# Later placement of the first branch's inverse RMS between ScalarE and VectorE, finer waits before the index matmuls, and a re-split of the last selection rounds

A Trainium2 kernel in raw Bass, reviewed for correctness before it was run.

## The reference

~~~python
import math
import jax, jax.numpy as jnp
from jax import lax
import numpy as np
D_MODEL = 1024
BATCH = 1
SEQ = 1024
DEPTH = 1
DEC_BATCH = 1
DEC_SEQ = 64
PAST_LEN = 512
CHUNK = 64
Q_BLOCK = 128
D_LRU = 1024
N_LRU_HEADS = 8
LRU_HEAD = D_LRU // N_LRU_HEADS
CONV_W = 4
LRU_C = 8.0
N_HEADS = 8
N_KV_HEADS = 2
HEAD_DIM = 128
GROUP = N_HEADS // N_KV_HEADS
D_ATT = N_HEADS * HEAD_DIM
KV_DIM = N_KV_HEADS * HEAD_DIM
N_IDX_HEADS = 8
IDX_DIM = 64
TOPK_MAX = 256
D_MIX = D_LRU + D_ATT
IN_SPLITS = (D_LRU, D_LRU, D_ATT, KV_DIM, KV_DIM, D_ATT, N_IDX_HEADS * IDX_DIM, IDX_DIM, N_IDX_HEADS)
IN_OFFSETS = (1024, 2048, 3072, 3328, 3584, 4608, 5120, 5184)
D_IN = 5192
EPS = 1e-6
kernel_name = "hybrid_rglru_dsa_stream_step"
def rms_norm(x, g):
    xf = x.astype(jnp.float32)
    y = xf * lax.rsqrt(jnp.mean(xf * xf, axis=-1, keepdims=True) + EPS)
    return (y * g.astype(jnp.float32)).astype(x.dtype)
def causal_conv(u, buf, w, b):
    T = u.shape[1]
    up = jnp.concatenate([buf.astype(u.dtype), u], axis=1)
    y = b
    for j in range(CONV_W):
        y = y + up[:, j:j + T] * w[j]
    return y, up[:, -(CONV_W - 1):]
def _lru_combine(left, right):
    a1, b1 = left
    a2, b2 = right
    return a1 * a2, a2 * b1 + b2
def rg_lru(u, h0, w_r, b_r, w_i, b_i, lam, reset_first):
    B, T, _ = u.shape
    uf = u.astype(jnp.float32)
    uh = uf.reshape(B, T, N_LRU_HEADS, LRU_HEAD)
    r = jax.nn.sigmoid(jnp.einsum('bthi,hij->bthj', uh, w_r.astype(jnp.float32)) + b_r.astype(jnp.float32)).reshape(B, T, D_LRU)
    gi = jax.nn.sigmoid(jnp.einsum('bthi,hij->bthj', uh, w_i.astype(jnp.float32)) + b_i.astype(jnp.float32)).reshape(B, T, D_LRU)
    log_a = -LRU_C * r * jax.nn.softplus(-lam.astype(jnp.float32))
    a = jnp.exp(log_a)
    mult = jnp.sqrt(-jnp.expm1(2.0 * log_a))
    if reset_first:
        mult = mult.at[:, 0].set(1.0)
    bterm = mult * gi * uf
    a_cum, b_cum = lax.associative_scan(_lru_combine, (a, bterm), axis=1)
    h = b_cum + a_cum * h0.astype(jnp.float32)[:, None]
    return h, h[:, -1]
def dsa_block(q, iq, iw, q_pos, k_all, v_all, ik_all, topk):
    B, Tq = q.shape[0], q.shape[1]
    L = k_all.shape[1]
    neg = jnp.finfo(jnp.float32).min
    key_pos = jnp.arange(L)
    adm = (key_pos[None, :] // CHUNK) <= (q_pos[:, None] // CHUNK)
    s = jnp.einsum('bthd,bsd->bths', iq.astype(jnp.float32), ik_all.astype(jnp.float32))
    score = jnp.einsum('bths,bth->bts', jax.nn.relu(s), iw.astype(jnp.float32))
    score = jnp.where(adm[None], score, neg)
    _, idx = lax.top_k(score, topk)
    valid = (idx // CHUNK) <= (q_pos[None, :, None] // CHUNK)
    kg = jax.vmap(lambda kk, ii: kk[ii])(k_all, idx)
    vg = jax.vmap(lambda vv, ii: vv[ii])(v_all, idx)
    qg = q.reshape(B, Tq, N_KV_HEADS, GROUP, HEAD_DIM).astype(jnp.float32)
    logits = jnp.einsum('bthgd,btkhd->bthgk', qg, kg.astype(jnp.float32)) * (HEAD_DIM ** -0.5)
    logits = jnp.where(valid[:, :, None, None, :], logits, neg)
    p = jax.nn.softmax(logits, axis=-1)
    o = jnp.einsum('bthgk,btkhd->bthgd', p, vg.astype(jnp.float32))
    return o.reshape(B, Tq, D_ATT)
def layer(x, c, conv_buf, h0, k_past, v_past, ik_past, pos0, reset_first,
          w_mod, b_mod, g_norm, w_in, conv_w, conv_b, w_r, b_r, w_i, b_i,
          lru_lambda, g_a, g_b, w_out):
    B, T, _ = x.shape
    dt = x.dtype
    mod = jax.nn.silu(c) @ w_mod + b_mod
    shift, scale, gate = jnp.split(mod, 3, axis=-1)
    hn = rms_norm(x, g_norm) * (1.0 + scale[:, None]) + shift[:, None]
    u = hn @ w_in
    xa, za, q, k, v, zb, iq, ik, iw = jnp.split(u, IN_OFFSETS, axis=-1)
    xa_c, conv_new = causal_conv(xa, conv_buf, conv_w, conv_b)
    h, h_last = rg_lru(xa_c, h0, w_r, b_r, w_i, b_i, lru_lambda, reset_first)
    ya = rms_norm(h.astype(dt), g_a) * jax.nn.silu(za)
    q = q.reshape(B, T, N_HEADS, HEAD_DIM)
    k = k.reshape(B, T, N_KV_HEADS, HEAD_DIM)
    v = v.reshape(B, T, N_KV_HEADS, HEAD_DIM)
    iq = iq.reshape(B, T, N_IDX_HEADS, IDX_DIM)
    iw = iw * ((N_IDX_HEADS * IDX_DIM) ** -0.5)
    k_all = jnp.concatenate([k_past.astype(dt), k], axis=1)
    v_all = jnp.concatenate([v_past.astype(dt), v], axis=1)
    ik_all = jnp.concatenate([ik_past.astype(dt), ik], axis=1)
    L = k_all.shape[1]
    topk = min(TOPK_MAX, L // 4)
    q_pos = pos0 + jnp.arange(T)
    if T >= Q_BLOCK and T % Q_BLOCK == 0:
        nblk = T // Q_BLOCK
        def to_blocks(a):
            return jnp.moveaxis(a.reshape((B, nblk, Q_BLOCK) + a.shape[2:]), 1, 0)
        ob = lax.map(lambda a: dsa_block(a[0], a[1], a[2], a[3], k_all, v_all, ik_all, topk),
                     (to_blocks(q), to_blocks(iq), to_blocks(iw), q_pos.reshape(nblk, Q_BLOCK)))
        ob = jnp.moveaxis(ob, 0, 1).reshape(B, T, D_ATT)
    else:
        ob = dsa_block(q, iq, iw, q_pos, k_all, v_all, ik_all, topk)
    yb = rms_norm(ob.astype(dt), g_b) * jax.nn.silu(zb)
    y = jnp.concatenate([ya, yb], axis=-1) @ w_out
    x_out = x + gate[:, None] * y
    return x_out, k, v, ik, h_last.astype(dt), conv_new
def setup_inputs(seed: int = 0) -> dict:
    key = jax.random.key(seed)
    ks = jax.random.split(key, 24)
    f32 = jnp.float32
    nrm = lambda k, s, sc: jax.random.normal(k, s, f32) * sc
    u = jax.random.uniform(ks[20], (DEPTH, D_LRU), f32, 0.9, 0.999)
    p = u ** (1.0 / LRU_C)
    lru_lambda = jnp.log(p) - jnp.log1p(-p)
    return {
        "x_prompt": nrm(ks[0], (BATCH, SEQ, D_MODEL), 1.0),
        "x_sample": nrm(ks[1], (DEC_BATCH, DEC_SEQ, D_MODEL), 1.0),
        "c_prompt": nrm(ks[2], (BATCH, D_MODEL), 1.0),
        "c_sample": nrm(ks[3], (DEC_BATCH, D_MODEL), 1.0),
        "cache_k": nrm(ks[4], (DEPTH, DEC_BATCH, PAST_LEN, N_KV_HEADS, HEAD_DIM), 1.0),
        "cache_v": nrm(ks[5], (DEPTH, DEC_BATCH, PAST_LEN, N_KV_HEADS, HEAD_DIM), 1.0),
        "cache_idx_k": nrm(ks[6], (DEPTH, DEC_BATCH, PAST_LEN, IDX_DIM), 1.0),
        "state_lru_h": nrm(ks[7], (DEPTH, DEC_BATCH, D_LRU), 0.5),
        "state_conv": nrm(ks[8], (DEPTH, DEC_BATCH, CONV_W - 1, D_LRU), 1.0),
        "w_mod": nrm(ks[9], (DEPTH, D_MODEL, 3 * D_MODEL), 0.5 * D_MODEL ** -0.5),
        "b_mod": nrm(ks[10], (DEPTH, 3 * D_MODEL), 0.02),
        "g_norm": 1.0 + nrm(ks[11], (DEPTH, D_MODEL), 0.02),
        "w_in": nrm(ks[12], (DEPTH, D_MODEL, D_IN), D_MODEL ** -0.5),
        "conv_w": nrm(ks[13], (DEPTH, CONV_W, D_LRU), CONV_W ** -0.5),
        "conv_b": nrm(ks[14], (DEPTH, D_LRU), 0.02),
        "w_r": nrm(ks[15], (DEPTH, N_LRU_HEADS, LRU_HEAD, LRU_HEAD), LRU_HEAD ** -0.5),
        "b_r": nrm(ks[16], (DEPTH, N_LRU_HEADS, LRU_HEAD), 0.02),
        "w_i": nrm(ks[17], (DEPTH, N_LRU_HEADS, LRU_HEAD, LRU_HEAD), LRU_HEAD ** -0.5),
        "b_i": nrm(ks[18], (DEPTH, N_LRU_HEADS, LRU_HEAD), 0.02),
        "lru_lambda": lru_lambda,
        "g_a": 1.0 + nrm(ks[19], (DEPTH, D_LRU), 0.02),
        "g_b": 1.0 + nrm(ks[21], (DEPTH, D_ATT), 0.02),
        "w_out": nrm(ks[22], (DEPTH, D_MIX, D_MODEL), D_MIX ** -0.5),
        "g_final": 1.0 + nrm(ks[23], (D_MODEL,), 0.02),
    }
def reference(x_prompt, x_sample, c_prompt, c_sample, cache_k, cache_v, cache_idx_k,
              state_lru_h, state_conv, w_mod, b_mod, g_norm, w_in, conv_w, conv_b,
              w_r, b_r, w_i, b_i, lru_lambda, g_a, g_b, w_out, g_final):
    dt = x_prompt.dtype
    Bp = x_prompt.shape[0]
    past_len = cache_k.shape[2]
    xp, xs = x_prompt, x_sample
    kp_l, vp_l, ikp_l, hp_l, cp_l = [], [], [], [], []
    ks_l, vs_l, iks_l, hs_l, cs_l = [], [], [], [], []
    for l in range(DEPTH):
        w = (w_mod[l], b_mod[l], g_norm[l], w_in[l], conv_w[l], conv_b[l], w_r[l], b_r[l],
             w_i[l], b_i[l], lru_lambda[l], g_a[l], g_b[l], w_out[l])
        xp, kp, vp, ikp, hp, cp = layer(
            xp, c_prompt,
            jnp.zeros((Bp, CONV_W - 1, D_LRU), dt), jnp.zeros((Bp, D_LRU), dt),
            jnp.zeros((Bp, 0, N_KV_HEADS, HEAD_DIM), dt), jnp.zeros((Bp, 0, N_KV_HEADS, HEAD_DIM), dt),
            jnp.zeros((Bp, 0, IDX_DIM), dt), 0, True, *w)
        xs, ks_, vs, iks, hs, cs = layer(
            xs, c_sample, state_conv[l], state_lru_h[l], cache_k[l], cache_v[l], cache_idx_k[l],
            past_len, False, *w)
        kp_l.append(kp); vp_l.append(vp); ikp_l.append(ikp); hp_l.append(hp); cp_l.append(cp)
        ks_l.append(ks_); vs_l.append(vs); iks_l.append(iks); hs_l.append(hs); cs_l.append(cs)
    y_prompt = rms_norm(xp, g_final)
    y_sample = rms_norm(xs, g_final)
    return (y_prompt, y_sample,
            jnp.stack(kp_l), jnp.stack(vp_l), jnp.stack(ikp_l), jnp.stack(hp_l), jnp.stack(cp_l),
            jnp.stack(ks_l), jnp.stack(vs_l), jnp.stack(iks_l), jnp.stack(hs_l), jnp.stack(cs_l))
_drawn_inputs = setup_inputs
def setup_inputs(seed=0):
    import zlib
    import numpy as np
    out = dict(_drawn_inputs(seed))
    spreads = {}
    factors = {'g_norm': 2.771, 'b_r': 8.0, 'b_i': 7.042, 'g_a': 8.0, 'g_b': 8.0, 'g_final': 2.902}
    for name, (base, spread) in spreads.items():
        noise = np.random.default_rng([zlib.crc32(name.encode()), seed]).standard_normal(out[name].shape)
        drawn = base * np.exp(spread * noise) if base else spread * noise
        out[name] = __import__('jax').numpy.asarray(drawn.astype(out[name].dtype))
    for name, factor in factors.items():
        out[name] = (out[name] * factor).astype(out[name].dtype)
    return out
~~~

## The kernel before

This version passed the check below.

Parts that the change does not touch are left out, as marked.

~~~python
import concourse.bass as bass
import concourse.mybir as mybir
import numpy as np
from concourse.alu_op_type import AluOpType as ALU
F32 = mybir.dt.float32
F32R = mybir.dt.float32r
BF16 = mybir.dt.bfloat16
ACT = mybir.ActivationFunctionType
AX = mybir.AxisListType
P = 128
D = 1024
KT = D // P
T_PROMPT = 1024
T_SAMPLE = 64
S0 = T_PROMPT + 4
TP = S0 + T_SAMPLE
NCH = 3
CH = TP // NCH
CHUNK = 64
PAST = 512
NKEY = T_PROMPT + PAST + T_SAMPLE
NH, NKV, GROUP = 8, 2, 4
IDX = 64
TOPK_P, TOPK_S = 256, 144
EPS = 1e-6
NEG = -3.4028234663852886e38
TAKEN = -3.0e38
BIAS = -1.0e30
SM_SCALE = P ** -0.5
IW_SCALE = (NH * IDX) ** -0.5
NT = 9
ROUND_ONE_TILES = (7, 6, 5, 4, 3, 2)
XA, ZA, QQ, KK, VV, ZB, IQ, IK = 0, 1024, 2048, 3072, 3328, 3584, 4608, 5120
V_SHIFT, V_SCALE, V_GATE, V_GN, V_CW, V_CB, V_LAM, V_BR, V_BI, V_GA, V_GB, V_H0, V_SC, V_DECAY, NVEC = (
    0, 8, 16, 24, 32, 64, 72, 80, 88, 96, 104, 112, 120, 144, 160)
J_IQ, J_Q, J_K, J_V, J_LRU, J_ZB, J_END = 1, 5, 13, 15, 17, 33, 41
S_LRU, S_ZB = 17, 49
SETS_PER_STEP = 4
# ... lines 39 to 45 left out
        return [(0, n)]
    return [(0, n // 2), (n // 2, n - n // 2)]
def score_at(i):
    if i == NT - 1:
        return sum(P * (t + 1) for t in range(2, 8))
    return sum(P * (t + 1) for t in range(2, i))
def bias_at(i):
    return sum(P * (t + 1) for t in range(min(i, NT - 1)))
SCORES = score_at(NT - 1) + PAST + T_SAMPLE
BIASES = bias_at(NT - 1) + PAST + T_SAMPLE
INDEX_TILES = (7, 6, 5, 4, 3, 2, 8)
POOL_TILES = (3, 8)
def index_units():
    parts = [[(i, h, p) for i in INDEX_TILES if (i in POOL_TILES) == pool for h in range(NH)
              for p in range(len(pieces_of(i)))] for pool in (False, True)]
    spread = [((n + 0.5) / len(part), unit) for part in parts for n, unit in enumerate(part)]
    return [unit for _, unit in sorted(spread)]
INDEX_UNITS = index_units()
def units_before(u):
    pool = INDEX_UNITS[u][0] in POOL_TILES
    return sum((i in POOL_TILES) == pool for i, _, _ in INDEX_UNITS[:u])
POOL_UNITS = sum(i in POOL_TILES for i, _, _ in INDEX_UNITS)
DVE_UNITS = len(INDEX_UNITS) - POOL_UNITS
Q_INSIDE = 2
Q_STEPS = [(b, c, k) for b in range(Q_INSIDE) for c in range(NCH) for k in range(KT)]
def q_step_after(u):
    return Q_STEPS[u // 2] if u % 2 and u // 2 < len(Q_STEPS) else None
PASSES = [(i, g) for i in (2, 8, 3, 4, 5, 6, 7, 1, 0) for g in range(NKV)]
SMALL_PASS = PASSES.index((1, 0))
def key_tiles(i):
    k0, n = keys_of(i)
    return [(k0 + P * t, min(P, n - P * t)) for t in range((n + P - 1) // P)]
OUT_ORDER = [(0, 0), (1, 0), (2, 0), (3, 0), (0, 1), (1, 1)]
for _t in range(4, NT):
    OUT_ORDER += [(_t, 0), (_t - 2, 1)]
OUT_ORDER += [(NT - 2, 1), (NT - 1, 1)]
WO_PASS = 4
INSIDE = 2
FILL_AFTER = {SMALL_PASS: 1, SMALL_PASS + 1: 2, SMALL_PASS + 2: 2, SMALL_PASS + 3: 4}
FILL_BEFORE = {SMALL_PASS + 1: 1, SMALL_PASS + 2: 3}
def attention_order():
    steps = [("head", u) for u in range(GROUP)] + [("turn", 0)]
    x = fills = 0
    def fill(n):
        nonlocal fills
        for _ in range(min(n, INSIDE * KT - fills)):
            steps.append(("fill", fills))
            fills += 1
            if fills % KT == 0:
                steps.append(("take", fills // KT - 1))
                steps.append(("prep", INSIDE + fills // KT - 1))
    for a, (i, g) in enumerate(PASSES):
        kts = len(key_tiles(i))
        more = a + 1 < len(PASSES)
        heads = [("head", u) for u in range(GROUP * (a + 1), GROUP * (a + 2))] if more else []
        at_once = -(-GROUP // max(1, kts - 2))
        for t in range(kts):
            last = t == kts - 1
            if last:
                steps += heads
                heads = []
                fill(FILL_BEFORE.get(a, 0))
            if more or not last:
                steps.append(("turn", x + 1))
                if a == SMALL_PASS - 1 and last:
                    steps.append(("prep", 0))
                if a == SMALL_PASS and last:
                    steps.append(("prep", 1))
            steps.append(("mix", x))
            x += 1
            steps += heads[:at_once]
            heads = heads[at_once:]
            fill(FILL_AFTER.get(a, 0))
        if not more:
            fill(INSIDE * KT)
        steps.append(("out", a))
    return steps
TURNS = [(a, t) for a, (i, g) in enumerate(PASSES) for t in range(len(key_tiles(i)))]
MOD_CHUNKS = 8
MOD_CH = 2 * D // MOD_CHUNKS
DVE_CHUNKS = (3, 4)
PE_CHUNKS = tuple(m for m in range(MOD_CHUNKS) if m not in DVE_CHUNKS)
DVE_COLS = slice(MOD_CH * DVE_CHUNKS[0], MOD_CH * (DVE_CHUNKS[-1] + 1))
EARLY_TILES = (0, 1, 2, 3)
LATE_TILES = (4, 5, 6, 7, 8)
POOL_LOW = (2, 5)
SHARED_ROUNDS = TOPK_S // 8
Q_ROUNDS = 12
TOPK_ROUNDS = TOPK_P // 8
LAST_ROUNDS = 1
FIRST_TILES = (7, 6)
FIRST_ROUNDS = (7, 7, 7, 6, 6, 6)
FIRST_SELECTION = 1 + max(units_before(u) for u, (i, _, _) in enumerate(INDEX_UNITS) if i in FIRST_TILES)
BEFORE_LRU = (ROUND_ONE_TILES, (5, 4, 3, 2))
EARLY = (5, 4, 3, 2)
LATE = ((7, 6), (7, 6, 3, 2))
PER_STEP = 2 * (len(EARLY) + sum(len(tiles) for tiles in LATE))
def build(nc, a):
    def sem(name):
        return nc.alloc_semaphore(name)
    base = (nc.sbuf_base + 31) // 32 * 32
    def at(name, shape, dt, off):
        return nc.alloc_sbuf_tensor_at(name, shape, dt, offset=off)
    def nbytes(shape, dt):
        n = 2 if dt == BF16 else 4
        for s in shape[1:]:
            n *= s
        return (n + 31) // 32 * 32
    class Zone:
        def __init__(self, start):
            self.start = self.end = start
        def take(self, name, shape, dt):
            t = at(name, shape, dt, self.end)
            self.end += nbytes(shape, dt)
            assert self.end <= nc.sbuf_usable_end, (name, self.end)
            return t
    keep = Zone(base)
    ident = keep.take("ident", [P, P], F32)
    ones = keep.take("ones", [P, P], F32)
    vec = keep.take("vec", [P, NVEC], F32)
    mod = keep.take("mod", [P, 16, 2], F32)
    shiftscale = keep.take("shiftscale", [P, KT, 2], F32)
    gate_cols = keep.take("gate_cols", [P, KT, 2], F32)
    silc = keep.take("silc", [P, KT, 2], F32)
    craw = keep.take("craw", [P, 2, KT], F32)
    conv_cols = keep.take("conv_cols", [P, NVEC // 8], F32)
    gate_cols_now = keep.take("gate_cols_now", [P, NVEC // 8], F32)
    soft = keep.take("soft", [P, 4, KT], F32)
    ssq = keep.take("ssq", [P, 3, NT], F32)
    norm_v = keep.take("norm_v", [P, NT], F32)
    norm_q = keep.take("norm_q", [P, NT], F32)
    norm_t = keep.take("norm_t", [P, NT], F32)
    rstd = keep.take("rstd", [P, 3, NT], F32)
    iw = keep.take("iw", [P, NT, NH], F32)
    small = keep.take("small", [P, 4, 8], F32)
# ... lines 181 to 284 left out
    ps = nc.alloc_psum_tensor("ps", [P, 8, 512], F32)
    q_s = nc.dram_tensor("q_scratch", [NH, P, TP], F32, kind="Internal").ap()
    k_s = nc.dram_tensor("k_scratch", [NKV, P, TP], F32, kind="Internal").ap()
    zb_s = nc.dram_tensor("zb_scratch", [NH, P, TP], F32, kind="Internal").ap()
    y_s = nc.dram_tensor("y_scratch", [2, KT, P, TP], F32, kind="Internal").ap()
# ... lines 290 to 335 left out
    ik_parts = sem("ik_parts")
    iq_done = sem("iq_done")
    iw_done = sem("iw_done")
    ik_out = sem("ik_out")
# ... lines 340 to 371 left out
    ssa_ready = sem("ssa_ready")
    ssa_read = sem("ssa_read")
    gate_ready = sem("gate_ready")
    gate_read = sem("gate_read")
# ... lines 376 to 431 left out
    with block:
# ... lines 433 to 813 left out
        def _(act):
# ... lines 815 to 817 left out
            def square_x(i):
# ... lines 819 to 822 left out
                nc.scalar.activation(stage[0:n, i % 2, 0:D], x_in[0:n, i, :], ACT.Square,
                                     accum_out=ssq[0:n, 0, i:i + 1]).then_inc(sq_done, 1)
            def root(n, rows_=P, cols=slice(0, NT)):
                act.wait_ge(rs_step, 6 * n + 1)
                nc.scalar.activation(norm_q[0:rows_, cols], norm_v[0:rows_, cols], ACT.Sqrt).then_inc(rs_sqrt, 1)
# ... lines 828 to 834 left out
            for i in EARLY_TILES:
                square_x(i)
            root(0, P, slice(0, len(EARLY_TILES)))
            square_x(4)
            for i in range(4):
                square_x(5 + i)
                read_turned(i)
            root(1, P, slice(len(EARLY_TILES), NT))
            act.wait_ge(vec_done, 1)
            nc.scalar.activation(soft[:, 0, :], vec[:, V_LAM:V_LAM + 8], ACT.Abs).then_inc(soft_act, 1)
# ... lines 845 to 878 left out
            for m in range(4):
# ... lines 880 to 882 left out
                if m >= 2:
                    act.wait_ge(iq_done, 4 * (m - 1))
                read_set(j, stage[:, j % 2, :], ACT.Copy)
                split_w(j % 2, (j + 2) // 2 + 1, 3 * j + 3)
            for u, (i, h, p_) in enumerate(INDEX_UNITS):
# ... lines 888 to 901 left out
                if k == KT - 1:
                    j = J_Q + b
                    act.wait_ge(set_ready, 3 * j + c + 1)
                    act.wait_ge(iq_done, 16)
                    nc.scalar.activation(stage[:, j % 2, CH * c:CH * (c + 1)], ps[:, 3 * (j % 2) + c, 0:CH],
                                         ACT.Copy).then_inc(set_read, 1)
# ... lines 908 to 993 left out
                act.wait_ge(decays, i * 2 + 1)
                act.wait_ge(hsq_step, i * 2 + 1)
                nc.scalar.activation(mult[:, :], decay_t[:, :], ACT.Square).then_inc(decays, 1)
                if not last:
                    first_tap(i + 1)
                act.wait_ge(mult_sq, i + 1)
                nc.scalar.activation(mult[:, :], mult[:, :], ACT.Sqrt).then_inc(mult_done, 1)
                if not last:
                    round_conv(i + 1)
            def read_zb(m, s):
                slot = (J_ZB + m) % 2
                act.wait_ge(staged[slot], 16 * (m // 2) + 80)
                read_set(s, stage[:, slot, :], ACT.Silu)
            with act.Fori(0, 7) as i:
                lru_step(i, False)
            lru_step(7, True)
            def split_q(p_):
                i, g = PASSES[p_]
                rows_ = tile_at(i)[1]
                heads = slice(GROUP * g, GROUP * (g + 1))
                act.wait_ge(q_in[g], 16 * (p_ // 2 + 1))
                if p_ >= 2:
                    act.wait_ge(qk_ready, GROUP * (p_ - 1))
                nc.scalar.activation(q_hi[:, heads, 0:rows_], q_raw[:, heads, 0:rows_], ACT.Copy).then_inc(q_hi_done, 1)
            def probs_of(u):
                if u >= GROUP * SMALL_PASS:
                    return probs_c[:, u % 8, :]
                return probs_a[:, u % 8, :] if u % 8 < 4 else probs_b[:, u % 8 - 4, :]
            def exponentials(n):
                i, g = PASSES[n // GROUP]
                rows_, keys = tile_at(i)[1], keys_of(i)[1]
                w = probs_of(n)[0:rows_, 0:keys]
                act.wait_ge(max_neg, n + 1)
                nc.scalar.activation(w, w, ACT.Exp, bias=small[0:rows_, 1, n % 8:n % 8 + 1], scale=SM_SCALE,
                                     accum_out=small[0:rows_, 2, n % 8:n % 8 + 1]).then_inc(exp_done, 1)
                p_ = n // GROUP
                if n % GROUP == GROUP - 1 and p_ + 1 < len(PASSES):
                    split_q(p_ + 1)
                k = p_ - WO_PASS
                if n % GROUP == GROUP - 1 and 0 <= k < KT:
                    act.wait_ge(wo_in[k % 2], 16 * (k // 2 + 1))
                    nc.scalar.activation(woa_hi[:, k, :], wo_raw[:, k % 2, :], ACT.Copy).then_inc(wo_hi_done, 1)
            read_set.parity = (S_ZB + 1) % 2
            for m in range(1, KT - 1):
                if J_ZB + 2 + m < J_END:
                    split_w((J_ZB + m) % 2, (J_ZB + 2 + m) // 2 + 1, 3 * (S_ZB + m) + 3)
                read_zb(m, S_ZB + m)
                if m == 3:
                    act.wait_ge(v_in, 48)
                    nc.scalar.activation(v_hi[:, 0:12, :], v_raw[:, 0:12, :], ACT.Copy).then_inc(v_hi_done, 1)
                    nc.scalar.activation(v_hi[0:T_SAMPLE, 12, :], v_raw[0:T_SAMPLE, 12, :], ACT.Copy).then_inc(v_hi_done, 1)
                if m == 4:
                    act.wait_ge(ssa_ready, 1)
                    nc.scalar.activation(ssq[:, 1, 0:8], ps[:, 6, 0:16:2], ACT.Copy).then_inc(ssa_read, 1)
                    nc.scalar.activation(ssq[0:T_SAMPLE, 1, 8:9], ps[0:T_SAMPLE, 6, 16:17], ACT.Copy).then_inc(ssa_read, 1)
                    act.wait_ge(lasts_ready, 1)
                    nc.scalar.activation(lasts_t[:, :], ps[0:64, 7, 0:P], ACT.Copy).then_inc(lasts_read, 1)
                if m == 5:
                    act.wait_ge(k_in, 64)
                    for g in range(NKV):
                        act.wait_ge(ck_t, g + 1)
                        nc.scalar.activation(k_raw[:, g, T_PROMPT:T_PROMPT + PAST], ps[:, 6 + g, :], ACT.Copy).then_inc(ck_read, 1)
                    act.wait_ge(ck_read, 2)
                    nc.scalar.activation(k_hi[:, :, :], k_raw[:, :, :], ACT.Copy).then_inc(k_hi_done, 1)
                if m == 6:
                    split_q(0)
                    root(2)
            slot = (J_ZB + 7) % 2
            act.wait_ge(staged[slot], 16 * 3 + 80)
            for c in range(NCH):
                if c == NCH - 1:
                    for n in range(GROUP):
                        exponentials(n)
                act.wait_ge(set_ready, 3 * (S_ZB + 7) + c + 1)
                nc.scalar.activation(stage[:, slot, CH * c:CH * (c + 1)], ps[:, 3 * ((S_ZB + 7) % 2) + c, 0:CH],
                                     ACT.Silu).then_inc(set_read, 1)
            def split_y(e):
                rows_ = tile_at(OUT_ORDER[e][0])[1]
                act.wait_ge(y_in[e % 2], 16 * (e // 2 + 1))
                if e >= 2:
                    act.wait_ge(proj_ready, e - 1)
                else:
                    act.wait_ge(turned, TURNS_UPTO[SMALL_PASS - 1])
                nc.scalar.activation(y_hi[:, e % 2, :, 0:rows_], y_raw[:, e % 2, :, 0:rows_], ACT.Copy).then_inc(y_hi_done, 1)
            due = []
            for kind, n in attention_order():
                if kind == "head" and n >= GROUP:
                    for u in due:
                        exponentials(u)
                    due = [n]
                elif kind == "turn":
                    p_, t = TURNS[n]
                    if due and due[0] // GROUP == p_:
                        exponentials(due.pop())
                    i = PASSES[p_][0]
                    rows_, kr = tile_at(i)[1], key_tiles(i)[t][1]
                    act.wait_ge(turned, n + 1)
                    if n >= 2:
                        act.wait_ge(mixed, n - 1)
                    nc.scalar.activation(pt_hi[0:kr, n % 2, 0:GROUP * rows_], ps[0:kr, 4 + n % 2, 0:GROUP * rows_],
                                         ACT.Copy).then_inc(pt_hi_done, 1)
                    for u in due:
                        exponentials(u)
# ... lines 1097 to 1114 left out
            for k in range(KT, KT + 4):
                split_wob(k)
            root(3)
            read_gate_rows(0)
            for k in range(KT + 4, 2 * KT):
# ... lines 1120 to 1125 left out
            for t in range(NT):
                rows_ = tile_at(t)[1]
                act.wait_ge(out_step, 3 * t + 3)
                nc.scalar.activation(acc[t % 3][0:rows_, :], y_fin[0:rows_, t % 2, :], ACT.Square,
                                     accum_out=ssq[0:rows_, 0, t:t + 1]).then_inc(fin_sq, 1)
                root(4 + t, rows_, slice(t, t + 1))
                for _ in range(2):
                    if e < 2 * NT:
# ... lines 1134 to 1136 left out
        def _(pe):
# ... lines 1138 to 1195 left out
                    x.then_inc(set_ready, 1)
                project.parity = 1 - project.parity
            project.parity = 0
            pe.wait_ge(mod_step, 1)
            pe.wait_ge(w_lo_done, 2)
            for k in range(KT):
                if k in POOL_LOW:
                    pe.wait_ge(h_lo_pool, POOL_LOW.index(k) + 1)
                else:
                    pe.wait_ge(h_lo_done, k + 1 - sum(q < k for q in POOL_LOW))
                for j in range(2):
                    width = (72, P)[j]
                    for c in range(NCH):
                        cols = slice(CH * c, CH * (c + 1))
                        x = split3(k, w_hi[:, j, k, 0:width], w_lo[:, j, k, 0:width], h_hi[:, k, cols], h_lo[:, k, cols],
                                   ps[0:width, 3 * j + c, 0:CH], k == 0, k == KT - 1)
                        if k == KT - 1:
                            x.then_inc(set_ready, 1)
            pe.wait_ge(cik_in, 16)
            pe.wait_ge(mod_step, 1)
            for t in range(4):
                x = nc.tensor.transpose(ps[0:IDX, 6, P * t:P * (t + 1)], cache_ik[:, t, :], ident[:, :])
            x.then_inc(cik_t, 1)
            pe.wait_ge(set_read, 3)
            pe.wait_ge(vec_done, 1)
            for i in range(NT):
                t0, n = tile_at(i)
                if i == 5:
                    pe.wait_ge(ik_read, 1)
                c = 72 * (i if i < 5 else i - 5)
                x = nc.tensor.transpose(ps[0:n, 7, c:c + 72], stage[0:72, 0, t0:t0 + n], ident[0:72, 0:72])
                if i in (4, NT - 1):
                    x.then_inc(ik_t, 1)
            for m in range(1, 4):
                j = J_IQ + m
                project(j, j, j % 2)
            pe.wait_ge(iq_done, 16)
            pe.wait_ge(ik_parts, 12)
            pe.wait_ge(ik_read, 2)
            for u, (i, h, p_) in enumerate(INDEX_UNITS):
                t0, rows_ = tile_at(i)
                off, n = pieces_of(i)[p_]
                k0 = keys_of(i)[0] + off
                if u >= 2:
                    pe.wait_ge(relu_done, u - 1)
                out = ps[0:rows_, 6 + u % 2, 0:n]
                nc.tensor.matmul(out, iq_parts[:, h, t0:t0 + rows_], ik_hi[:, k0:k0 + n], start=True, stop=False)
                nc.tensor.matmul(out, iq_parts[:, h, t0:t0 + rows_], ik_lo[:, k0:k0 + n], start=False,
                                 stop=True).then_inc(index_ready, 1)
                if q_step_after(u):
                    b, c, k = q_step_after(u)
                    j, cols = J_Q + b, slice(CH * c, CH * (c + 1))
                    if k == 0:
                        pe.wait_ge(w_lo_done, j + 1)
                        pe.wait_ge(set_read, 3 * j + c + 1 - 6)
                    x = split3(k, w_hi[:, j % 2, k, :], w_lo[:, j % 2, k, :], h_hi[:, k, cols], h_lo[:, k, cols],
                               ps[:, 3 * (j % 2) + c, 0:CH], k == 0, k == KT - 1)
                    if k == KT - 1:
                        x.then_inc(set_ready, 1)
            project.parity = J_Q % 2
            with pe.Fori(1, 4) as i:
                for u in range(2):
                    project(i * 2 + (J_Q + u), i * 2 + (J_Q + u), (J_Q + u) % 2)
            def turn_rows(m):
                slot = (J_K + m) % 2
                pe.wait_ge(set_read, 3 * (J_K + m) + 3)
                for part, tiles in enumerate((range(0, 4), range(4, 8), (8,))):
                    bank = (6, 7, 6)[part]
                    if part < 2:
                        if m >= 1:
                            pe.wait_ge(kv_read, 3 * m)
                        else:
                            pe.wait_ge(relu_done, len(INDEX_UNITS))
                    else:
                        pe.wait_ge(kv_read, 3 * m + 1)
                    for q, i in enumerate(tiles):
                        t0, n = tile_at(i)
                        x = nc.tensor.transpose(ps[0:n, bank, P * q:P * (q + 1)], stage[:, slot, t0:t0 + n], ident[:, :])
                    x.then_inc(kv_t, 1)
            for m in range(4):
# ... lines 1276 to 1318 left out
            for g in range(NKV):
                pe.wait_ge(ssa_read if g == 0 else lasts_read, 2 if g == 0 else 1)
                for t in range(4):
                    x = nc.tensor.transpose(ps[:, 6 + g, P * t:P * (t + 1)], cache_k_rows[:, t, P * g:P * (g + 1)], ident[:, :])
# ... lines 1323 to 1454 left out
        def _(dve):
            V = nc.vector
            V.memset(ssq[:, :, :], 1.0).then_inc(init_done, 1)
            dve.wait_ge(vec_t, 1)
            V.tensor_copy(vec[:, 0:V_DECAY], ps[:, 5, 0:V_DECAY]).then_inc(vec_done, 1)
            dve.wait_ge(vec_done, 1)
            def inv_rms(n, src, dst, rows_=P, cols=slice(0, NT)):
                v, q, t = norm_v[0:rows_, cols], norm_q[0:rows_, cols], norm_t[0:rows_, cols]
                src, dst = src[0:rows_, cols], dst[0:rows_, cols]
# ... lines 1464 to 1479 left out
            def diag_x(i):
                V.tensor_scalar(x_diags[:, i, :], ident[:, :], rstd[:, 0, i:i + 1], None, ALU.mult).then_inc(x_diag, 1)
            dve.wait_ge(const_done, 3)
            read_mod(0)
            read_mod(1)
            dve.wait_ge(sq_done, len(EARLY_TILES))
            inv_rms(0, ssq[:, 0, :], rstd[:, 0, :], P, slice(0, len(EARLY_TILES)))
            for i in EARLY_TILES:
                diag_x(i)
            dve.wait_ge(sq_done, NT)
            inv_rms(1, ssq[:, 0, :], rstd[:, 0, :], P, slice(len(EARLY_TILES), NT))
            for i in LATE_TILES:
                diag_x(i)
# ... lines 1493 to 1561 left out
            for m in range(4):
                j = J_IQ + m
                src = stage[:, j % 2, :]
                dve.wait_ge(set_read, 3 * j + 3)
                V.tensor_copy(iq_parts[lower, 2 * m, :], src[lower]).then_inc(iq_done, 1)
                V.tensor_copy(iq_parts[upper, 2 * m + 1, :], src[upper]).then_inc(iq_done, 1)
                dve.wait_ge(iq_done, 4 * m + 2)
                V.tensor_tensor(iq_parts[upper, 2 * m, :], src[lower], f32(iq_parts[lower, 2 * m, :]),
                                ALU.subtract).then_inc(iq_done, 1)
                V.tensor_tensor(iq_parts[lower, 2 * m + 1, :], src[upper], f32(iq_parts[upper, 2 * m + 1, :]),
                                ALU.subtract).then_inc(iq_done, 1)
            def mask(i):
                end = score_at(i) + P * (i + 1)
# ... lines 1575 to 1663 left out
                V.scalar_tensor_tensor(y_a[:, :], hidden[:, :], col(V_GA, i), silu_z[:, :], ALU.mult, ALU.mult).then_inc(lru, 1)
                done = 2 * len(EARLY)
                for tiles in LATE:
                    select_round(tiles, i * PER_STEP + (n_select + done))
                    done += 2 * len(tiles)
            other_taps(0)
            for tiles in BEFORE_LRU:
                select_round(tiles, n_select)
                n_select += 2 * len(tiles)
            with dve.Fori(0, 7) as i:
                lru_step(i, False)
            lru_step(7, True)
            n_select += PER_STEP * KT
            dve.wait_ge(gate_ready, KT)
            V.tensor_tensor(gate_cols[:, :, :], ps[:, 7, 0:16].rearrange("p (m b) -> p m b", b=2),
                            vec[:, V_GATE:V_GATE + 8].unsqueeze(2).broadcast_to([P, 8, 2]), ALU.add).then_inc(gate_read, 1)
            with dve.Fori(0, SHARED_ROUNDS - Q_ROUNDS) as i:
                select_round((8,), i * 2 + n_select)
            n_select += 2 * (SHARED_ROUNDS - Q_ROUNDS)
            left = {i: TOPK_ROUNDS - Q_ROUNDS - FIRST_ROUNDS.count(i) - sum(i in tiles for tiles in BEFORE_LRU)
                    - KT * sum(i in tiles for tiles in (EARLY, *LATE)) for i in ROUND_ONE_TILES}
            def rounds_left(keep):
                n = n_select
                while max(left.values()) > keep:
                    tiles = tuple(i for i in ROUND_ONE_TILES if left[i])
                    rounds = min(min(left[i] for i in tiles), max(left.values()) - keep)
                    with dve.Fori(0, rounds) as i:
                        select_round(tiles, i * (2 * len(tiles)) + n)
                    n += 2 * len(tiles) * rounds
                    for i in tiles:
                        left[i] -= rounds
                return n
            n_select = rounds_left(LAST_ROUNDS)
            dve.wait_ge(k_hi_done, 1)
            V.tensor_tensor(k_lo[:, 1, :], k_raw[:, 1, :], f32(k_hi[:, 1, :]), ALU.subtract).then_inc(k_lo_dve, 1)
            n_select = rounds_left(0)
            dve.wait_ge(ssa_read, 2)
            inv_rms(2, ssq[:, 1, :], rstd[:, 1, :])
            dve.wait_ge(kv_out[0], 64)
            dve.wait_ge(kv_out[1], 64)
            dve.wait_ge(ya_out, 129)
            dve.wait_ge(select, n_select)
            n0 = bias_at(2)
            V.memset(bias[:, 0:n0], 0.0).then_inc(bias_done, 1)
            dve.wait_ge(bias_done, 1)
            for i in (0, 1):
                end = bias_at(i) + P * (i + 1)
                V.memset(bias[0:CHUNK, end - CHUNK:end], BIAS).then_inc(bias_done, 1)
            V.tensor_scalar(bias[:, n0:bias_at(8)], scores[:, 0:score_at(8)], TAKEN, BIAS,
                            ALU.not_equal, ALU.mult).then_inc(bias_done, 1)
            V.tensor_scalar(bias[0:T_SAMPLE, bias_at(8):], scores[0:T_SAMPLE, score_at(8):], TAKEN, BIAS,
                            ALU.not_equal, ALU.mult).then_inc(bias_done, 1)
            dve.wait_ge(bias_done, 5)
            def probs_of(u):
                if u >= GROUP * SMALL_PASS:
                    return probs_c[:, u % 8, :]
                return probs_a[:, u % 8, :] if u % 8 < 4 else probs_b[:, u % 8 - 4, :]
            def diag_of(u):
                return diag_a[:, u % 8, :] if u % 8 < 4 else diag_b[:, u % 8 - 4, :]
            def invert(u):
                r = tile_at(PASSES[u // GROUP][0])[1]
                dve.wait_ge(exp_done, u + 1)
                V.reciprocal(small[0:r, 3, u % 8:u % 8 + 1], small[0:r, 2, u % 8:u % 8 + 1]).then_inc(inv_done, 1)
                dve.wait_ge(inv_done, u + 1)
                V.tensor_scalar(diag_of(u)[0:r, 0:r], ident[0:r, 0:r], small[0:r, 3, u % 8:u % 8 + 1], None,
                                ALU.mult).then_inc(diag_ready, 1)
            def scale_first(t):
                e = OUT_ORDER.index((t, 0))
                r = slice(0, tile_at(t)[1])
                dve.wait_ge(proj_ready, e + 1)
                if t >= 3:
                    dve.wait_ge(fin_sq, t - 2)
                V.tensor_scalar(acc[t % 3][r, :], banks(e, r), rstd[r, 1, t:t + 1], None, ALU.mult).then_inc(a_scaled, 1)
            def banks(e, r):
                b = 2 if e < INSIDE else 2 * ((e - INSIDE) % 4)
                return ps[r, b:b + 2, :].rearrange("p b n -> p (b n)")
            waiting = []
            for kind, n in attention_order():
                if kind == "head":
                    p_ = n // GROUP
                    i, g = PASSES[p_]
                    rows_, keys = tile_at(i)[1], keys_of(i)[1]
                    dve.wait_ge(qk_ready, n + 1)
                    if n >= 8:
                        dve.wait_ge(turned, TURNS_UPTO[p_ - 2])
                    b = logits_bank(n)
                    src = ps[0:rows_, b:b + (keys + 511) // 512, :].rearrange("p b n -> p (b n)")[:, 0:keys]
                    c = n % 8
                    V.tensor_tensor_reduce(probs_of(n)[0:rows_, 0:keys], src, bias[0:rows_, bias_at(i):bias_at(i) + keys],
                                           1.0, NEG, ALU.add, ALU.max, small[0:rows_, 0, c:c + 1]).then_inc(logits, 1)
                    dve.wait_ge(logits, n + 1)
                    V.tensor_scalar(small[0:rows_, 1, c:c + 1], small[0:rows_, 0, c:c + 1], -SM_SCALE, None,
                                    ALU.mult).then_inc(max_neg, 1)
                    late = False
                    for u in waiting:
                        invert(u)
                    waiting = [n]
                elif kind == "turn":
                    p_, t = TURNS[n]
                    i = PASSES[p_][0]
                    rows_, kr = tile_at(i)[1], key_tiles(i)[t][1]
                    if n == 0 or waiting and (waiting[0] // GROUP == p_ or late):
                        for u in waiting:
                            invert(u)
                        waiting = []
                    late = True
                    dve.wait_ge(pt_hi_done, n + 1)
                    V.tensor_tensor(pt_lo[0:kr, n % 2, 0:GROUP * rows_], ps[0:kr, 4 + n % 2, 0:GROUP * rows_],
                                    f32(pt_hi[0:kr, n % 2, 0:GROUP * rows_]), ALU.subtract).then_inc(pt_lo_done, 1)
                elif kind == "out":
                    i, g = PASSES[n]
                    rows_ = tile_at(i)[1]
                    dve.wait_ge(o_sq_done, n + 1)
                    dve.wait_ge(zb_in[g], 16 * (n // 2 + 1))
                    if n >= 1:
                        dve.wait_ge(yb_out, 16 * n)
                    V.tensor_tensor(y_b[:, 0:GROUP * rows_].rearrange("p (h t) -> p h t", h=GROUP),
                                    ps[:, 6 + n % 2, 0:GROUP * rows_].rearrange("p (h t) -> p h t", h=GROUP),
                                    silu_zb[:, GROUP * g:GROUP * (g + 1), 0:rows_], ALU.mult).then_inc(yb_done, 1)
                elif kind == "take":
                    scale_first(OUT_ORDER[n][0])
            dve.wait_ge(yb_out, 16 * len(PASSES))
            dve.wait_ge(osum, 3 * len(PASSES) + 1)
            for b in range(2):
                for k in range(KT):
                    V.tensor_scalar(y_fin[:, b, P * k:P * (k + 1)], ident[:, :], gate_cols[:, k, b:b + 1], None,
                                    ALU.mult).then_inc(diag_done, 1)
            def split_wob(k):
                dve.wait_ge(wo_hi_done, KT + k + 1)
                V.tensor_tensor(wob_lo[:, k, :], wo_raw[:, k % 2, :], f32(wob_hi[:, k, :]), ALU.subtract).then_inc(wob_lo_done, 1)
            for k in range(4):
                split_wob(k)
            scale_first(2)
            dve.wait_ge(ssb_ready, 1)
            V.tensor_copy(ssq[:, 2, 0:8], ps[:, 6, 0:16:2]).then_inc(ssb_read, 1)
            V.tensor_copy(ssq[0:T_SAMPLE, 2, 8:9], ps[0:T_SAMPLE, 6, 16:17]).then_inc(ssb_read, 1)
            dve.wait_ge(ssb_read, 2)
            inv_rms(3, ssq[:, 2, :], rstd[:, 2, :])
            for k in range(4, KT):
                split_wob(k)
            dve.wait_ge(gf_in, 16)
            dve.wait_ge(grow_read, 2)
            for t in range(NT):
# ... lines 1807 to 1811 left out
                dve.wait_ge(a_scaled, t + 1)
                V.scalar_tensor_tensor(w, banks(e, r), rstd[r, 2, t:t + 1], w, ALU.mult, ALU.add).then_inc(out_step, 1)
                dve.wait_ge(out_step, 3 * t + 1)
                V.tensor_tensor(w, w, gate_rows[r, 0 if t < NT - 1 else 1, :], ALU.mult).then_inc(out_step, 1)
# ... lines 1816 to 1820 left out
                dve.wait_ge(fin_sq, t + 1)
                inv_rms(4 + t, ssq[:, 0, :], rstd[:, 0, :], rows_, slice(t, t + 1))
                V.scalar_tensor_tensor(y, y, rstd[r, 0, t:t + 1], gf_rows[r, :], ALU.mult, ALU.mult).then_inc(fin_done, 1)
                if t + 3 < NT:
                    scale_first(t + 3)
# ... lines 1826 to 1829 left out
TURNS_UPTO = [sum(len(key_tiles(i)) for i, _ in PASSES[:p + 1]) for p in range(len(PASSES))]
_INS = ["x_prompt", "x_sample", "c_prompt", "c_sample", "cache_k", "cache_v", "cache_idx_k", "state_lru_h",
        "state_conv", "w_mod", "b_mod", "g_norm", "w_in", "conv_w", "conv_b", "w_r", "b_r", "w_i", "b_i",
        "lru_lambda", "g_a", "g_b", "w_out", "g_final"]
_OUTS = [("y_prompt", (1, T_PROMPT, D)), ("y_sample", (1, T_SAMPLE, D)),
# ... lines 1835 to 1838 left out
def kernel(**inputs):
# ... lines 1840 to 1843 left out
    for name in _INS:
        x = np.ascontiguousarray(inputs[name])
        arrays[f"in_{name}"] = x
        aps[name] = nc.dram_tensor(f"in_{name}", x.shape, mybir.dt.from_np(x.dtype), kind="ExternalInput").ap()
    for name, shape in _OUTS:
        aps[name] = nc.dram_tensor(f"out_{name}", shape, F32, kind="ExternalOutput").ap()
# ... lines 1850 to 1853 left out
~~~

## The change

The change takes the inverse RMS of the recurrent branch off the path into attention, because `rstd[:, 1, :]` is first needed by `scale_first` near the end of attention. Its square root on ScalarE moves behind the exponentials of head 59, and its VectorE part moves to head 60. The index matmuls now wait only for the query heads they read instead of all eight. `LAST_ROUNDS` goes from 1 to 3, so `k_lo` is produced earlier, with more selection work left behind it.

~~~diff
--- before.py
+++ after.py
@@ -78,8 +78,9 @@
 OUT_ORDER = [(0, 0), (1, 0), (2, 0), (3, 0), (0, 1), (1, 1)]
 for _t in range(4, NT):
     OUT_ORDER += [(_t, 0), (_t - 2, 1)]
 OUT_ORDER += [(NT - 2, 1), (NT - 1, 1)]
+ROOT_HEAD = 59
 WO_PASS = 4
 INSIDE = 2
 FILL_AFTER = {SMALL_PASS: 1, SMALL_PASS + 1: 2, SMALL_PASS + 2: 2, SMALL_PASS + 3: 4}
 FILL_BEFORE = {SMALL_PASS + 1: 1, SMALL_PASS + 2: 3}
@@ -131,9 +132,9 @@
 POOL_LOW = (2, 5)
 SHARED_ROUNDS = TOPK_S // 8
 Q_ROUNDS = 12
 TOPK_ROUNDS = TOPK_P // 8
-LAST_ROUNDS = 1
+LAST_ROUNDS = 3
 FIRST_TILES = (7, 6)
 FIRST_ROUNDS = (7, 7, 7, 6, 6, 6)
 FIRST_SELECTION = 1 + max(units_before(u) for u, (i, _, _) in enumerate(INDEX_UNITS) if i in FIRST_TILES)
 BEFORE_LRU = (ROUND_ONE_TILES, (5, 4, 3, 2))
@@ -1026,8 +1027,10 @@
                 act.wait_ge(max_neg, n + 1)
                 nc.scalar.activation(w, w, ACT.Exp, bias=small[0:rows_, 1, n % 8:n % 8 + 1], scale=SM_SCALE,
                                      accum_out=small[0:rows_, 2, n % 8:n % 8 + 1]).then_inc(exp_done, 1)
                 p_ = n // GROUP
+                if n == ROOT_HEAD:
+                    root(2)
                 if n % GROUP == GROUP - 1 and p_ + 1 < len(PASSES):
                     split_q(p_ + 1)
                 k = p_ - WO_PASS
                 if n % GROUP == GROUP - 1 and 0 <= k < KT:
@@ -1056,9 +1059,8 @@
                     act.wait_ge(ck_read, 2)
                     nc.scalar.activation(k_hi[:, :, :], k_raw[:, :, :], ACT.Copy).then_inc(k_hi_done, 1)
                 if m == 6:
                     split_q(0)
-                    root(2)
             slot = (J_ZB + 7) % 2
             act.wait_ge(staged[slot], 16 * 3 + 80)
             for c in range(NCH):
                 if c == NCH - 1:
@@ -1228,15 +1230,15 @@
                     x.then_inc(ik_t, 1)
             for m in range(1, 4):
                 j = J_IQ + m
                 project(j, j, j % 2)
-            pe.wait_ge(iq_done, 16)
             pe.wait_ge(ik_parts, 12)
             pe.wait_ge(ik_read, 2)
             for u, (i, h, p_) in enumerate(INDEX_UNITS):
                 t0, rows_ = tile_at(i)
                 off, n = pieces_of(i)[p_]
                 k0 = keys_of(i)[0] + off
+                pe.wait_ge(iq_done, 4 * (h // 2 + 1))
                 if u >= 2:
                     pe.wait_ge(relu_done, u - 1)
                 out = ps[0:rows_, 6 + u % 2, 0:n]
                 nc.tensor.matmul(out, iq_parts[:, h, t0:t0 + rows_], ik_hi[:, k0:k0 + n], start=True, stop=False)
@@ -1696,10 +1698,8 @@
             n_select = rounds_left(LAST_ROUNDS)
             dve.wait_ge(k_hi_done, 1)
             V.tensor_tensor(k_lo[:, 1, :], k_raw[:, 1, :], f32(k_hi[:, 1, :]), ALU.subtract).then_inc(k_lo_dve, 1)
             n_select = rounds_left(0)
-            dve.wait_ge(ssa_read, 2)
-            inv_rms(2, ssq[:, 1, :], rstd[:, 1, :])
             dve.wait_ge(kv_out[0], 64)
             dve.wait_ge(kv_out[1], 64)
             dve.wait_ge(ya_out, 129)
             dve.wait_ge(select, n_select)
@@ -1757,8 +1757,11 @@
                     late = False
                     for u in waiting:
                         invert(u)
                     waiting = [n]
+                    if n == ROOT_HEAD + 1:
+                        dve.wait_ge(ssa_read, 2)
+                        inv_rms(2, ssq[:, 1, :], rstd[:, 1, :])
                 elif kind == "turn":
                     p_, t = TURNS[n]
                     i = PASSES[p_][0]
                     rows_, kr = tile_at(i)[1], key_tiles(i)[t][1]
~~~

## The check

The check is the build for the chip, then a run in the instruction-level simulator with its race detector on. The run must end, and the outputs must be finite and agree with the reference within bounds. The ways it can end:

A. it passes
B. a data race: two accesses to the same memory (SBUF, PSUM or DRAM) that nothing orders, a PSUM bank conflict among them
C. a semaphore race: a wait that different increments can meet, or an increment or clear that is not ordered with a wait and can change what the wait sees
D. deadlock or hang: instructions wait on each other for ever, whether the build finds the cycle, the simulator stops, or the run times out
E. NaN or inf turns up in an output or on the way
F. wrong values: finite, but they differ from the reference by more than the check allows
G. a read of memory that was never written or still holds another tile's data, or an access out of bounds
H. the build refuses the kernel: no space, an operand or instruction that the hardware rules do not allow, or a check of the builder such as low-precision accumulation
I. the chip stops the program with an error

## The review, before the run

**Moved inverse RMS: the handshake.** `root(2)` on ScalarE starts with `act.wait_ge(rs_step, 6 * n + 1)`, so it needs `rs_step >= 13`. `inv_rms(0)` and `inv_rms(1)` account for 12. Only the first step of `inv_rms(2)` on VectorE can supply the 13th. That call now sits in the "head" branch under `if n == ROOT_HEAD + 1`, so it runs at head 60.

**Numbers.** `PASSES` lists tiles 2, 8, 3, 4, 5, 6, 7, 1, 0 with two groups each, so (1, 0) is pass 14 and `SMALL_PASS` is 14. Heads 56 to 59 belong to pass 14 and head 60 opens pass 15. Key tiles per pass are 3, 5, 4, 5, 6, 7, 8 for the first seven tiles. Passes 0 to 13 therefore hold 76 turns, and turn 76 is the first of pass 14.

**ScalarE order.** Pass 13 has 8 key tiles and `at_once` is 1, so head 59 is listed after its fourth mix. The next step is turn 73. There ScalarE copies `pt_hi` (`pt_hi_done` becomes 74) and then runs `for u in due: exponentials(u)` with `due = [59]`. After the Exp it reaches `root(2)` and blocks. Everything later on ScalarE is behind that wait: `split_q(15)` and the `pt_hi` copies of turns 74, 75, 76 and on.

**VectorE order.** Before head 60, VectorE must pass turns 74, 75 and 76, because heads 60 to 63 are listed after the first mix of pass 14. At turn 74 it can finish `invert(59)`, since `exp_done` is already 60. It then meets `dve.wait_ge(pt_hi_done, n + 1)`, which needs 75. That increment is behind `root(2)`. ScalarE waits for VectorE's head 60, and VectorE waits for ScalarE's turn 74.

**A second cycle at the same place.** Even without those turns, head 60 begins with `dve.wait_ge(qk_ready, n + 1)`, i.e. 61. The query product of pass 15 needs `q_hi` from `split_q(15)`, which follows `root(2)` in `exponentials(59)`. The PE wait is not shown, but the data dependence is plain. Two of the three engines stop, and PE soon runs out of inputs. No other increment of `rs_step` can release ScalarE.

**Other effects of the move.**
- `ssq`, `norm_*` and `rstd` are in the `keep` zone, so nothing shown reuses them.
- The call order 2, then 3, is kept, so the `6 * n + 1` counts stay consistent.
- The first "take" comes after eight fills, in pass 16, so a completed `inv_rms(2)` at head 60 would be early enough for `scale_first(0)`.
- VectorE's `bias` writes lose an indirect order after ScalarE's `read_zb(6)` and `split_q(0)`. The `stage`, `q_raw` and `q_hi` buffers remain in use during attention, so an overlay with `bias` is unlikely.

**Index waits.** Heads 2m and 2m+1 are complete after `4 * m + 4` increments of `iq_done`, all from VectorE in order. `4 * (h // 2 + 1)` is exactly that. `ik_parts` and `ik_read` are still waited for, which covers banks 6 and 7. ScalarE still waits for `iq_done` 16 before it overwrites `stage` with query sets.

**Selection rounds.** `left` is 0, 0, 10, 10, 2, 2 for tiles 7, 6, 5, 4, 3, 2. With `keep` 3 the rounds are 2 over four tiles and 5 over two, then 3 over two. Before it was 2, 7, 1. The totals match, so `n_select` ends at the same value. The earlier wait on `k_hi_done` does not depend on those rounds.

**Numerics.** The values and formulas are unchanged; only the time of computation moves.

The least trusted place is `root(2)` inside `exponentials`, paired with `inv_rms(2)` at head 60.

A 4%, B 4%, C 1%, D 88%, E 0.5%, F 1%, G 0.5%, H 0.5%, I 0.5%.

Forecast: D.

## The result

The version deadlocked.

~~~text
DeadlockException: Deadlock detected!
simulate(): machine quiescent with 27 timeline(s) still parked — deadlock:
  core 0 I-1000: parked on DeviceAcquire { device: Engine { engine: Pool, component: WAIT_STAGE }, role: OTHER, parts: DeviceParts { mask: 65535, mode: 0 } }
  core 0 I-1002: parked on DeviceAcquire { device: Engine { engine: Pool, component: ISSUE_QUEUE }, role: OTHER, parts: DeviceParts { mask: 65535, mode: 0 } }
  core 0 I-2338: parked on SemWait { wait: SyncWait { sync_type: semaphore, id: 132, ant_name: Some("rs_step"), wait_mode: sem_ge_imm, wait_value: Some(13), wait_reg: None }, receive_overhead_ns: 8 }
  core 0 I-2340: parked on DeviceAcquire { device: Engine { engine: Activation, component: WAIT_STAGE }, role: OTHER, parts: DeviceParts { mask: 65535, mode: 0 } }
  core 0 I-510: parked on SemWait { wait: SyncWait { sync_type: semaphore, id: 223, ant_name: Some("yb_done"), wait_mode: sem_ge_imm, wait_value: Some(14), wait_reg: None }, receive_overhead_ns: 0 }
  core 0 I-6082: parked on DeviceAcquire { device: Engine { engine: PE, component: WAIT_STAGE }, role: OTHER, parts: DeviceParts { mask: 65535, mode: 0 } }
  core 0 I-6082: parked on SemWait { wait: SyncWait { sync_type: semaphore, id: 219, ant_name: Some("pt_lo_done"), wait_mode: sem_ge_imm, wait_value: Some(75), wait_reg: None }, receive_overhead_ns: 29 }
  core 0 I-6083: parked on DeviceAcquire { device: Engine { engine: PE, component: WAIT_STAGE }, role: OTHER, parts: DeviceParts { mask: 65535, mode: 0 } }
  core 0 I-6084: parked on DeviceAcquire { device: Engine { engine: PE, component: WAIT_STAGE }, role: OTHER, parts: DeviceParts { mask: 65535, mode: 0 } }
  core 0 I-6086: parked on DeviceAcquire { device: Engine { engine: PE, component: WAIT_STAGE }, role: OTHER, parts: DeviceParts { mask: 65535, mode: 0 } }
  core 0 I-8688: parked on SemWait { wait: SyncWait { sync_type: semaphore, id: 218, ant_name: Some("pt_hi_done"), wait_mode: sem_ge_imm, wait_value: Some(75), wait_reg: None }, receive_overhead_ns: 7 }
  core 0 I-8690: parked on DeviceAcquire { device: Engine { engine: DVE, component: WAIT_STAGE }, role: OTHER, parts: DeviceParts { mask: 65535, mode: 0 } }
  core 0 I-8692: parked on DeviceAcquire { device: Engine { engine: DVE, component: WAIT_STAGE }, role: OTHER, parts: DeviceParts { mask: 65535, mode: 0 } }
  core 0 I-8695: parked on DeviceAcquire { device: Engine { engine: DVE, component: WAIT_STAGE }, role: OTHER, parts: DeviceParts { mask: 65535, mode: 0 } }
[cut]
~~~

## The repair

A later version passed the same check. Against the failing version:

~~~diff
--- before.py
+++ after.py
@@ -73,19 +73,18 @@
 PASSES = [(i, g) for i in (2, 8, 3, 4, 5, 6, 7, 1, 0) for g in range(NKV)]
 SMALL_PASS = PASSES.index((1, 0))
 def key_tiles(i):
     k0, n = keys_of(i)
     return [(k0 + P * t, min(P, n - P * t)) for t in range((n + P - 1) // P)]
 OUT_ORDER = [(0, 0), (1, 0), (2, 0), (3, 0), (0, 1), (1, 1)]
 for _t in range(4, NT):
     OUT_ORDER += [(_t, 0), (_t - 2, 1)]
 OUT_ORDER += [(NT - 2, 1), (NT - 1, 1)]
-ROOT_HEAD = 59
 WO_PASS = 4
 INSIDE = 2
 FILL_AFTER = {SMALL_PASS: 1, SMALL_PASS + 1: 2, SMALL_PASS + 2: 2, SMALL_PASS + 3: 4}
 FILL_BEFORE = {SMALL_PASS + 1: 1, SMALL_PASS + 2: 3}
 def attention_order():
     steps = [("head", u) for u in range(GROUP)] + [("turn", 0)]
     x = fills = 0
     def fill(n):
         nonlocal fills
@@ -1022,20 +1021,18 @@
                 return probs_a[:, u % 8, :] if u % 8 < 4 else probs_b[:, u % 8 - 4, :]
             def exponentials(n):
                 i, g = PASSES[n // GROUP]
                 rows_, keys = tile_at(i)[1], keys_of(i)[1]
                 w = probs_of(n)[0:rows_, 0:keys]
                 act.wait_ge(max_neg, n + 1)
                 nc.scalar.activation(w, w, ACT.Exp, bias=small[0:rows_, 1, n % 8:n % 8 + 1], scale=SM_SCALE,
                                      accum_out=small[0:rows_, 2, n % 8:n % 8 + 1]).then_inc(exp_done, 1)
                 p_ = n // GROUP
-                if n == ROOT_HEAD:
-                    root(2)
                 if n % GROUP == GROUP - 1 and p_ + 1 < len(PASSES):
                     split_q(p_ + 1)
                 k = p_ - WO_PASS
                 if n % GROUP == GROUP - 1 and 0 <= k < KT:
                     act.wait_ge(wo_in[k % 2], 16 * (k // 2 + 1))
                     nc.scalar.activation(woa_hi[:, k, :], wo_raw[:, k % 2, :], ACT.Copy).then_inc(wo_hi_done, 1)
             read_set.parity = (S_ZB + 1) % 2
             for m in range(1, KT - 1):
                 if J_ZB + 2 + m < J_END:
@@ -1054,18 +1051,19 @@
                 if m == 5:
                     act.wait_ge(k_in, 64)
                     for g in range(NKV):
                         act.wait_ge(ck_t, g + 1)
                         nc.scalar.activation(k_raw[:, g, T_PROMPT:T_PROMPT + PAST], ps[:, 6 + g, :], ACT.Copy).then_inc(ck_read, 1)
                     act.wait_ge(ck_read, 2)
                     nc.scalar.activation(k_hi[:, :, :], k_raw[:, :, :], ACT.Copy).then_inc(k_hi_done, 1)
                 if m == 6:
                     split_q(0)
+                    root(2)
             slot = (J_ZB + 7) % 2
             act.wait_ge(staged[slot], 16 * 3 + 80)
             for c in range(NCH):
                 if c == NCH - 1:
                     for n in range(GROUP):
                         exponentials(n)
                 act.wait_ge(set_ready, 3 * (S_ZB + 7) + c + 1)
                 nc.scalar.activation(stage[:, slot, CH * c:CH * (c + 1)], ps[:, 3 * ((S_ZB + 7) % 2) + c, 0:CH],
                                      ACT.Silu).then_inc(set_read, 1)
@@ -1693,18 +1691,20 @@
                         select_round(tiles, i * (2 * len(tiles)) + n)
                     n += 2 * len(tiles) * rounds
                     for i in tiles:
                         left[i] -= rounds
                 return n
             n_select = rounds_left(LAST_ROUNDS)
             dve.wait_ge(k_hi_done, 1)
             V.tensor_tensor(k_lo[:, 1, :], k_raw[:, 1, :], f32(k_hi[:, 1, :]), ALU.subtract).then_inc(k_lo_dve, 1)
             n_select = rounds_left(0)
+            dve.wait_ge(ssa_read, 2)
+            inv_rms(2, ssq[:, 1, :], rstd[:, 1, :])
             dve.wait_ge(kv_out[0], 64)
             dve.wait_ge(kv_out[1], 64)
             dve.wait_ge(ya_out, 129)
             dve.wait_ge(select, n_select)
             n0 = bias_at(2)
             V.memset(bias[:, 0:n0], 0.0).then_inc(bias_done, 1)
             dve.wait_ge(bias_done, 1)
             for i in (0, 1):
                 end = bias_at(i) + P * (i + 1)
@@ -1752,21 +1752,18 @@
                     V.tensor_tensor_reduce(probs_of(n)[0:rows_, 0:keys], src, bias[0:rows_, bias_at(i):bias_at(i) + keys],
                                            1.0, NEG, ALU.add, ALU.max, small[0:rows_, 0, c:c + 1]).then_inc(logits, 1)
                     dve.wait_ge(logits, n + 1)
                     V.tensor_scalar(small[0:rows_, 1, c:c + 1], small[0:rows_, 0, c:c + 1], -SM_SCALE, None,
                                     ALU.mult).then_inc(max_neg, 1)
                     late = False
                     for u in waiting:
                         invert(u)
                     waiting = [n]
-                    if n == ROOT_HEAD + 1:
-                        dve.wait_ge(ssa_read, 2)
-                        inv_rms(2, ssq[:, 1, :], rstd[:, 1, :])
                 elif kind == "turn":
                     p_, t = TURNS[n]
                     i = PASSES[p_][0]
                     rows_, kr = tile_at(i)[1], key_tiles(i)[t][1]
                     if n == 0 or waiting and (waiting[0] // GROUP == p_ or late):
                         for u in waiting:
                             invert(u)
                         waiting = []
                     late = True
~~~

## Which parts matter

Each of these was run through the same check:

- the repair without its part at lines 82 to 82 (from `ROOT_HEAD = 59`) of the failing version: passed the check
- only the part of the repair at lines 1031 to 1032 (from `if n == ROOT_HEAD:`) of the failing version: deadlocked, as before
- only the part of the repair at lines 1063 to 1063 (from `slot = (J_ZB + 7) % 2`) of the failing version: deadlocked, as before
- only the part of the repair at lines 1702 to 1702 (from `dve.wait_ge(kv_out[0], 64)`) of the failing version: deadlocked, as before
- only the part of the repair at lines 1761 to 1763 (from `if n == ROOT_HEAD + 1:`) of the failing version: deadlocked, as before
- the repair without its part at lines 1063 to 1063 (from `slot = (J_ZB + 7) % 2`) of the failing version: deadlocked, as before

## Why

**The lines.** The fault lies in where two halves of one handshake were put. ScalarE's half is `if n == ROOT_HEAD:` followed by `root(2)`, inside `exponentials`. VectorE's half is `if n == ROOT_HEAD + 1:` followed by `inv_rms(2, ssq[:, 1, :], rstd[:, 1, :])`. `root(2)` begins with `act.wait_ge(rs_step, 6 * n + 1)`, which is 13. The body of `inv_rms` is left out, but the stride in that wait implies six steps per call. Calls 0 and 1 then bring the count to 12, and only the first step of `inv_rms(2)` can make it 13.

**The code order.** `PASSES` makes (1, 0) pass 14. Tiles 2, 8, 3, 4, 5, 6, 7 have 3, 5, 4, 5, 6, 7, 8 key tiles, so passes 0 to 13 own turns 0 to 75 and pass 13 owns 68 to 75. Inside pass 13 `at_once` is 1. `attention_order` then lists: mix 71, head 59, turn 73, mix 72, turn 74, mix 73, turn 75, mix 74, turn 76, prep 0, mix 75, out 13. Pass 14 opens with turn 77, mix 76 and heads 60 to 63.

- On ScalarE, turn 73 does its `pt_hi` copy (the 74th) and then `exponentials(59)`. After the Exp comes `root(2)`. The copy of turn 74 stands behind it.
- On VectorE, turn 74 stands before head 60 and hence before `inv_rms(2)`.

**The cycle.** ScalarE stops in `root(2)` and waits for VectorE's head 60. VectorE finishes `invert(59)`, since that Exp is done, and stops in turn 74 at `dve.wait_ge(pt_hi_done, n + 1)`, waiting for ScalarE. The tool shows these two waits: `rs_step` at 13 and `pt_hi_done` at 75. PE is parked on `pt_lo_done` at 75, which VectorE would raise in turn 74. The wait for `yb_done` at 14 fits out 13, which VectorE never reaches.

**The repair.** It puts `root(2)` back after `split_q(0)` at `m == 6`, and `inv_rms(2)` back before the bias work. It also removes both late copies. VectorE's first step then precedes head 0 in its program, and ScalarE's root precedes `exponentials(0)`. Neither half stands behind attention work that needs the other, so this cures the cycle. It gives up the later placement.

**What the part runs decide.**
- Removing only the late `root(2)`, or only the late `inv_rms(2)`, still deadlocks: one half is left without its partner.
- Adding only the early `root(2)`, or only the early `inv_rms(2)`, still deadlocks: its partner is still at head 60 or head 59.
- The repair without the early `root(2)` deadlocks, so that line is necessary.
- The repair that keeps `ROOT_HEAD = 59` passes; the constant alone does nothing.

Where each of those runs parked is not shown. Leaving one late copy in place beside the rest of the repair was not run.

**What has nothing to do with it.** `LAST_ROUNDS = 3` and `pe.wait_ge(iq_done, 4 * (h // 2 + 1))` are untouched by the repair, and the repaired version passed with both.

**Not settled.** The heads of pass 15 also need `split_q(15)`, which stands behind `root(2)` in `exponentials(59)`. That looks like a second cycle, but PE's wait is left out and the run stopped at the first one. Whether a late placement with other head numbers would work was not run.

## On a chip

Yes, it would hang there too: ScalarE and VectorE each wait for a semaphore that only the other can raise, behind its own stalled wait. This rests on the code's order of waits and on the Trainium skill's page "Debugging Trainium Hangs", which names an unsatisfiable set of semaphore waits as a cause of a kernel hang, and its page on PSUM, which calls the ScalarE and VectorE queues strict FIFO.

## The review in hindsight

The review was right in letter and cause. The deciding step was to lay both engines' programs along `attention_order`. ScalarE runs `exponentials(59)` inside turn 73, so `pt_hi_done` stands at 74 when `root(2)` blocks. VectorE must get through turn 74 before head 60. The review's "It then meets `dve.wait_ge(pt_hi_done, n + 1)`, which needs 75" is the value in the tool's message, and `rs_step >= 13` matches as well.

One small omission: it names only "turns 74, 75 and 76" as what VectorE must pass before head 60. `steps.append(("turn", x + 1))` comes before `steps.append(("mix", x))`, so turn 77 also precedes mix 76 and head 60. The cycle closes at turn 74 already, so nothing hangs on it.

The "second cycle" through `split_q(15)` is sound on the data dependence shown, but the run neither confirms nor refutes it. The review's clearance of the index waits and of the selection rounds is borne out, since both stayed in the version that passed.

## What to carry to other kernels

When a handshake between two in-order engines is moved into a software-pipelined sequence, write out both engines' programs around the new places. For each blocked wait, check that the partner reaches its increment without needing anything that stands behind that wait. Neighbouring step numbers do not mean neighbouring times: here heads 59 and 60 lie several turns apart, and those turns need both engines. Move both halves together, because the part runs show that one half added or removed alone still deadlocks.
